# Rearranged DRAM scratch layouts for the S5 output (`yscr`) and the decode values (`vscr`), with the DMAs and semaphore counts that go with them

A Trainium2 kernel in raw Bass, reviewed for correctness before it was run.

## The reference

~~~python
import math
import jax, jax.numpy as jnp
from jax import lax
import numpy as np
D_MODEL = 1024
BATCH = 1
SEQ = 1024
DEPTH = 1
DEC_BATCH = 8
DEC_SEQ = 1
PAST_LEN = 8192
PAGE_SIZE = 128
D_MIX = D_MODEL
D_HGRN = D_MIX // 2
D_S5 = D_MIX - D_HGRN
HGRN_HEAD_DIM = 128
HGRN_HEADS = D_HGRN // HGRN_HEAD_DIM
HGRN_CHUNK = 64
S5_GROUP_CH = 16
S5_GROUPS = D_S5 // S5_GROUP_CH
S5_STATE = 64
D_FF = ((8 * D_MODEL // 3 + 127) // 128) * 128
CONV_W = 3
D_IN_PROJ = 4 * D_HGRN + D_S5
ALPHA = (2 * DEPTH) ** 0.25
BETA = (8 * DEPTH) ** -0.25
LN_EPS = 1e-5
RMS_EPS = 1e-6
F_FLOOR = 1e-20
kernel_name = "hymba_hgrn2_s5_convffn_deepnorm_step"
def layer_norm(x, g, b):
    xf = x.astype(jnp.float32)
    mu = jnp.mean(xf, axis=-1, keepdims=True)
    xc = xf - mu
    var = jnp.mean(xc * xc, axis=-1, keepdims=True)
    return (xc * lax.rsqrt(var + LN_EPS) * g.astype(jnp.float32) + b.astype(jnp.float32)).astype(x.dtype)
def hgrn2_chunked(q, log_f, k, v, s0):
    B, T, H, DK = q.shape
    DV = v.shape[-1]
    c = min(HGRN_CHUNK, T)
    n = -(-T // c)
    pad = n * c - T
    def to_chunks(a):
        a = jnp.pad(a, ((0, 0), (0, pad), (0, 0), (0, 0)))
        return a.reshape(B, n, c, H, a.shape[-1]).transpose(1, 0, 2, 3, 4)
    causal = jnp.tril(jnp.ones((c, c), dtype=bool))[None, :, :, None, None]
    def step(S, inp):
        qc, lfc, kc, vc = inp
        b = jnp.cumsum(lfc, axis=1)
        diff = b[:, :, None] - b[:, None]
        decay = jnp.where(causal, jnp.exp(jnp.where(causal, diff, 0.0)), 0.0)
        scores = jnp.einsum('bthd,btshd,bshd->btsh', qc, decay, kc)
        o = (jnp.einsum('btsh,bshe->bthe', scores, vc)
             + jnp.einsum('bthd,bhde->bthe', qc * jnp.exp(b), S))
        b_last = b[:, -1]
        S_new = (jnp.exp(b_last)[..., None] * S
                 + jnp.einsum('bshd,bshe->bhde', kc * jnp.exp(b_last[:, None] - b), vc))
        return S_new, o
    S, o = lax.scan(step, s0, (to_chunks(q), to_chunks(log_f), to_chunks(k), to_chunks(v)))
    o = o.transpose(1, 0, 2, 3, 4).reshape(B, n * c, H, DV)[:, :T]
    return o, S
def hgrn2_mixer(q, fz, iv, g, lb, norm_g, s0):
    B, T, _ = q.shape
    f32 = jnp.float32
    fz32 = fz.astype(f32)
    lb32 = lb.astype(f32)
    f = lb32 + (1.0 - lb32) * jax.nn.sigmoid(fz32)
    log_f = jnp.log(jnp.maximum(f, F_FLOOR))
    k = (1.0 - lb32) * jax.nn.sigmoid(-fz32)
    heads = lambda a: a.reshape(B, T, HGRN_HEADS, HGRN_HEAD_DIM)
    o, s_new = hgrn2_chunked(heads(q.astype(f32)), heads(log_f), heads(k),
                             heads(iv.astype(f32)), s0.astype(f32))
    o = o * lax.rsqrt(jnp.mean(o * o, axis=-1, keepdims=True) + RMS_EPS) * norm_g.astype(f32)
    o = o.reshape(B, T, D_HGRN) * jax.nn.sigmoid(g.astype(f32))
    return o, s_new
def _complex_affine_combine(e1, e2):
    a1r, a1i, b1r, b1i = e1
    a2r, a2i, b2r, b2i = e2
    return (a2r * a1r - a2i * a1i,
            a2r * a1i + a2i * a1r,
            a2r * b1r - a2i * b1i + b2r,
            a2r * b1i + a2i * b1r + b2i)
def s5_mixer(u, lam_re, lam_im, log_dt, b_re, b_im, c_re, c_im, d_skip, w_glu, h_re0, h_im0):
    B, T, _ = u.shape
    f32 = jnp.float32
    u32 = u.astype(f32)
    ug = u32.reshape(B, T, S5_GROUPS, S5_GROUP_CH)
    lr = jnp.minimum(lam_re.astype(f32), -1e-4)
    li = lam_im.astype(f32)
    dt = jnp.exp(log_dt.astype(f32))[:, None]
    mag = jnp.exp(lr * dt)
    ab_re = mag * jnp.cos(li * dt)
    ab_im = mag * jnp.sin(li * dt)
    den = lr * lr + li * li
    nr = ab_re - 1.0
    coef_re = (nr * lr + ab_im * li) / den
    coef_im = (ab_im * lr - nr * li) / den
    br = b_re.astype(f32)
    bi = b_im.astype(f32)
    bb_re = coef_re[..., None] * br - coef_im[..., None] * bi
    bb_im = coef_re[..., None] * bi + coef_im[..., None] * br
    bu_re = jnp.einsum('btgj,gpj->tbgp', ug, bb_re)
    bu_im = jnp.einsum('btgj,gpj->tbgp', ug, bb_im)
    hr = h_re0.astype(f32)
    hi = h_im0.astype(f32)
    bu_re = bu_re.at[0].add(ab_re * hr - ab_im * hi)
    bu_im = bu_im.at[0].add(ab_re * hi + ab_im * hr)
    a_re = jnp.broadcast_to(ab_re, (T, 1, S5_GROUPS, S5_STATE))
    a_im = jnp.broadcast_to(ab_im, (T, 1, S5_GROUPS, S5_STATE))
    _, _, xr, xi = lax.associative_scan(_complex_affine_combine, (a_re, a_im, bu_re, bu_im), axis=0)
    y = (jnp.einsum('tbgp,gjp->btgj', xr, c_re.astype(f32))
         - jnp.einsum('tbgp,gjp->btgj', xi, c_im.astype(f32)))
    y = y.reshape(B, T, D_S5) + d_skip.astype(f32) * u32
    y = jax.nn.gelu(y, approximate=False)
    y = y * jax.nn.sigmoid(y @ w_glu.astype(f32))
    return y, xr[-1], xi[-1]
def conv_ffn(x, w_up, conv_w, conv_b, w_down, buf):
    T = x.shape[1]
    up = x @ w_up
    padded = jnp.concatenate([buf.astype(up.dtype), up], axis=1)
    h = conv_b + padded[:, 0:T] * conv_w[0]
    for j in range(1, CONV_W):
        h = h + padded[:, j:j + T] * conv_w[j]
    val, gate = jnp.split(h, 2, axis=-1)
    out = (jax.nn.silu(gate) * val) @ w_down
    return out, padded[:, -(CONV_W - 1):]
def trunk(x, s_hgrn, s_re, s_im, buf, params):
    (w_in, lb_logits, hgrn_norm_g, lam_re, lam_im, log_dt, b_re, b_im, c_re, c_im, d_skip,
     w_glu, w_out, ln1_g, ln1_b, w_up, conv_w, conv_b, w_down, ln2_g, ln2_b) = params
    sm = jax.nn.softmax(lb_logits.astype(jnp.float32), axis=0)
    lower_bounds = jnp.cumsum(sm, axis=0) - sm[0:1]
    new_h, new_re, new_im, new_buf = [], [], [], []
    for l in range(DEPTH):
        proj = x @ w_in[l]
        q, fz, iv, g, u = jnp.split(proj, [D_HGRN, 2 * D_HGRN, 3 * D_HGRN, 4 * D_HGRN], axis=-1)
        o_a, sa = hgrn2_mixer(q, fz, iv, g, lower_bounds[l], hgrn_norm_g[l], s_hgrn[l])
        o_b, sr, si = s5_mixer(u, lam_re[l], lam_im[l], log_dt[l], b_re[l], b_im[l],
                               c_re[l], c_im[l], d_skip[l], w_glu[l], s_re[l], s_im[l])
        mix = jnp.concatenate([o_a.astype(x.dtype), o_b.astype(x.dtype)], axis=-1) @ w_out[l]
        x = layer_norm(ALPHA * x + mix, ln1_g[l], ln1_b[l])
        ff, nb = conv_ffn(x, w_up[l], conv_w[l], conv_b[l], w_down[l], buf[l])
        x = layer_norm(ALPHA * x + ff, ln2_g[l], ln2_b[l])
        new_h.append(sa)
        new_re.append(sr)
        new_im.append(si)
        new_buf.append(nb)
    return x, jnp.stack(new_h), jnp.stack(new_re), jnp.stack(new_im), jnp.stack(new_buf)
def setup_inputs(seed: int = 0) -> dict:
    key = jax.random.key(seed)
    ks = jax.random.split(key, 32)
    f32 = jnp.float32
    nrm = lambda k, shape, s: jax.random.normal(k, shape, f32) * s
    lam_im_base = math.pi * jnp.arange(S5_STATE, dtype=f32)
    return {
        "x_prompt": nrm(ks[0], (BATCH, SEQ, D_MODEL), 1.0),
        "x_sample": nrm(ks[1], (DEC_BATCH, DEC_SEQ, D_MODEL), 1.0),
        "state_hgrn": nrm(ks[2], (DEPTH, DEC_BATCH, HGRN_HEADS, HGRN_HEAD_DIM, HGRN_HEAD_DIM), 0.5),
        "state_s5_re": nrm(ks[3], (DEPTH, DEC_BATCH, S5_GROUPS, S5_STATE), 0.5),
        "state_s5_im": nrm(ks[4], (DEPTH, DEC_BATCH, S5_GROUPS, S5_STATE), 0.5),
        "cache_ffn_conv": nrm(ks[5], (DEPTH, DEC_BATCH, CONV_W - 1, 2 * D_FF), 1.0),
        "w_in": nrm(ks[6], (DEPTH, D_MODEL, D_IN_PROJ), D_MODEL ** -0.5),
        "hgrn_lb_logits": nrm(ks[7], (DEPTH, D_HGRN), 0.1),
        "hgrn_norm_g": 1.0 + nrm(ks[8], (DEPTH, HGRN_HEAD_DIM), 0.02),
        "s5_lambda_re": -0.5 + nrm(ks[9], (DEPTH, S5_GROUPS, S5_STATE), 0.01),
        "s5_lambda_im": lam_im_base + nrm(ks[10], (DEPTH, S5_GROUPS, S5_STATE), 0.01),
        "s5_log_dt": jax.random.uniform(ks[11], (DEPTH, S5_GROUPS), f32,
                                        math.log(0.001), math.log(0.1)),
        "s5_b_re": nrm(ks[12], (DEPTH, S5_GROUPS, S5_STATE, S5_GROUP_CH), (2 * S5_GROUP_CH) ** -0.5),
        "s5_b_im": nrm(ks[13], (DEPTH, S5_GROUPS, S5_STATE, S5_GROUP_CH), (2 * S5_GROUP_CH) ** -0.5),
        "s5_c_re": nrm(ks[14], (DEPTH, S5_GROUPS, S5_GROUP_CH, S5_STATE), (2 * S5_STATE) ** -0.5),
        "s5_c_im": nrm(ks[15], (DEPTH, S5_GROUPS, S5_GROUP_CH, S5_STATE), (2 * S5_STATE) ** -0.5),
        "s5_d": nrm(ks[16], (DEPTH, D_S5), 1.0),
        "w_glu": nrm(ks[17], (DEPTH, D_S5, D_S5), D_S5 ** -0.5),
        "w_out": nrm(ks[18], (DEPTH, D_MIX, D_MODEL), BETA * D_MIX ** -0.5),
        "ln1_g": 1.0 + nrm(ks[19], (DEPTH, D_MODEL), 0.02),
        "ln1_b": nrm(ks[20], (DEPTH, D_MODEL), 0.01),
        "w_ffn_up": nrm(ks[21], (DEPTH, D_MODEL, 2 * D_FF), D_MODEL ** -0.5),
        "ffn_conv_w": nrm(ks[22], (DEPTH, CONV_W, 2 * D_FF), CONV_W ** -0.5),
        "ffn_conv_b": nrm(ks[23], (DEPTH, 2 * D_FF), 0.01),
        "w_ffn_down": nrm(ks[24], (DEPTH, D_FF, D_MODEL), BETA * D_FF ** -0.5),
        "ln2_g": 1.0 + nrm(ks[25], (DEPTH, D_MODEL), 0.02),
        "ln2_b": nrm(ks[26], (DEPTH, D_MODEL), 0.01),
    }
def reference(x_prompt, x_sample, state_hgrn, state_s5_re, state_s5_im, cache_ffn_conv,
              w_in, hgrn_lb_logits, hgrn_norm_g, s5_lambda_re, s5_lambda_im, s5_log_dt,
              s5_b_re, s5_b_im, s5_c_re, s5_c_im, s5_d, w_glu, w_out, ln1_g, ln1_b,
              w_ffn_up, ffn_conv_w, ffn_conv_b, w_ffn_down, ln2_g, ln2_b):
    params = (w_in, hgrn_lb_logits, hgrn_norm_g, s5_lambda_re, s5_lambda_im, s5_log_dt,
              s5_b_re, s5_b_im, s5_c_re, s5_c_im, s5_d, w_glu, w_out, ln1_g, ln1_b,
              w_ffn_up, ffn_conv_w, ffn_conv_b, w_ffn_down, ln2_g, ln2_b)
    bp = x_prompt.shape[0]
    f32 = jnp.float32
    zero_h = jnp.zeros((DEPTH, bp, HGRN_HEADS, HGRN_HEAD_DIM, HGRN_HEAD_DIM), f32)
    zero_s = jnp.zeros((DEPTH, bp, S5_GROUPS, S5_STATE), f32)
    zero_buf = jnp.zeros((DEPTH, bp, CONV_W - 1, 2 * D_FF), x_prompt.dtype)
    y_prompt, h_p, re_p, im_p, buf_p = trunk(x_prompt, zero_h, zero_s, zero_s, zero_buf, params)
    y_sample, h_s, re_s, im_s, buf_s = trunk(x_sample, state_hgrn, state_s5_re, state_s5_im,
                                             cache_ffn_conv, params)
    return (y_prompt, y_sample, h_p, re_p, im_p, buf_p, h_s, re_s, im_s, buf_s)
_drawn_inputs = setup_inputs
def setup_inputs(seed=0):
    import zlib
    import numpy as np
    out = dict(_drawn_inputs(seed))
    spreads = {}
    factors = {'hgrn_norm_g': 8.0,
     's5_lambda_re': 4.075,
     'ln1_g': 2.715,
     'ln1_b': 5.65,
     'ffn_conv_b': 8.0,
     'ln2_g': 2.804,
     'ln2_b': 5.605}
    for name, (base, spread) in spreads.items():
        noise = np.random.default_rng([zlib.crc32(name.encode()), seed]).standard_normal(out[name].shape)
        drawn = base * np.exp(spread * noise) if base else spread * noise
        out[name] = __import__('jax').numpy.asarray(drawn.astype(out[name].dtype))
    for name, factor in factors.items():
        out[name] = (out[name] * factor).astype(out[name].dtype)
    return out
~~~

## The kernel before

This version passed the check below.

Parts that the change does not touch are left out, as marked.

~~~python
import concourse.bass as bass
from concourse import mybir
from contextlib import ExitStack
F32 = mybir.dt.float32
F32R = mybir.dt.float32r
ALU = mybir.AluOpType
ACT = mybir.ActivationFunctionType
P = 128
D = 1024
KD = D // P
TP = 1024
NS = 8
T = TP + NS
NB = 3
CW = T // NB
HEADS = 4
CH = 128
NC = TP // CH
FF = 2816
JT = FF // P
G = 32
GC = G // HEADS
PR = GC // 2
SS = 64
L = 8
NL = TP // L
UC = NS + NL + NS
HC = NS + 1 + NL
ALPHA = 2.0 ** 0.25
LN_EPS = 1e-5
RMS_EPS = 1e-6
F_FLOOR = 1e-20
PARTS = [(0, 4), (4, 4), (8, 4), (12, 4), (16, 6)]
NK = max(n for _, n in PARTS[:-1])
QW = T // 4
# ... lines 36 to 38 left out
INV_TWO_PI = 0.15915494309189535
ROUND = 12582912.0
PI_SAFE = 3.1415925
U_N, F_N, GLU_N, OUT_N, FFN_N = 0, 4, 16, 20, 22
Y_GROUPS = [(0, 2, 4), (1, 3, 5), (6,), (7,)]
LEVELS = [1, 2, 4, 8, 16, 32, 64]
LAST = [(m, b) for m in range(2) for b in range(NB)] + [(m, b) for b in range(NB) for m in range(2, KD)]
HELD = 2 * NB
ACT_LEVEL = 6
HB = CH // 2
SB = CH // 4
LAST_BANKS = [3 * m + b for m, b in LAST[:HELD]]
SQ_SLOTS = 6
LOW_AFTER = 2
OUTS = [(m, b) for b in range(NB) for m in range(2, KD)]
AHEAD = [*range(HEADS, KD), *range(HEADS - 1)]
def unit_of(kind, h):
    return F_N + 3 * h + kind
DIRECT = (14, 15)
# ... lines 58 to 63 left out
PART = 1.32
Z_AFTER = {1: "z", 2: "zh", 3: "zl"}
LO_BEGIN, LO_END = 11, OUT_N + 2
LO_AFTER = 2
X_BUFS = 6
START = (3, 2)
WARM = 10
# ... lines 71 to 77 left out
SLOTS = [
# ... lines 79 to 83 left out
TAIL = "kt 1 kv 2 o save rload wh2 wl2 2 ms0 1 ms1 1 f30 m30 ms2 1 f31 l30 m31 f32 ahead p30 l31 m32 wh3 l32 p31 p32"
# ... lines 85 to 223 left out
ORDER = order()
# ... lines 225 to 242 left out
USES = bank_uses()
AHEAD_BANK = USES[("ms", HEADS - 1, 1)][0]
def out_bank(i):
    return i % 6 if i else 6 + AHEAD_BANK
KH = KD // 2
HW = KH * P
PLAIN = 2
COMBOS = ("A11", "S3", "S2", "S1", "A12", "S4", "A22")
PREPARED = COMBOS
SUMS = ("S3", "S2", "S1", "S4")
GROUPS = [("P10", "A11"), ("P11", "A11"), ("P70", "S3"), ("P60", "S2"), ("P61", "S2"), ("P71", "S3"), ("P50", "S1"),
          ("P51", "S1"), ("P20", "A12"), ("P21", "A12"), ("P30", "S4"), ("P31", "S4"), ("P40", "A22"), ("P41", "A22")]
PIECES = ("P10", "P11", "U20", "U21", "U40", "U41", "C120", "C121")
T_SUMS = ("T10", "T30", "T20", "T40", "T11", "T31", "T21", "T41")
T_PARTS = ("T30", "T20", "T21", "T31", "T10", "T11", "T40", "T41")
STAGE = (0, 1, 2, 3, 0, 1, 2, 3)
MIXES = ("C220", "C221", "C110", "C111", "C210", "C211")
# ... lines 260 to 264 left out
STAGES = stages()
# ... lines 266 to 272 left out
JOBS = [w for st in STAGES[1:] for w in weights_of(st)]
HI_COUNT = {w: i + 1 for i, w in enumerate(JOBS)}
LO_COUNT = {w: i + 1 for kinds in (("combo",), ("tile", "down", "last")) for i, w in enumerate(w for w in JOBS if w[0] in kinds)}
SUM_COUNT = {("combo", j, x): len(SUMS) * (j - PLAIN) + i + 1 for j in range(PLAIN, JT) for i, x in enumerate(SUMS)}
# ... lines 277 to 294 left out
LOAD = load_numbers()
# ... lines 296 to 302 left out
def slot_users():
    before, user = {}, {}
    for st in STAGES:
        for w in weights_of(st):
            if w[0] == "last" and w[2] >= 2:
                continue
# ... lines 309 to 312 left out
BEFORE = slot_users()
# ... lines 314 to 331 left out
def layer(nc, xT, w_units, w_v, w_glu, w_out, w_up, w_dn, s5q, s5p, dskip, lbl, normg, lnp, convp, s0, cache_old,
          yT, hp, s5st, cache_new, hs, cache_row0):
    ctx = ExitStack()
    with ctx:
        def sb(name, shape, dt=F32, c=ctx):
            return c.enter_context(nc.sbuf_tensor(name, shape, dt))
        def sem(name):
            return ctx.enter_context(nc.semaphore(name))
        XH, XL = sb("XH", [P, KD, T], F32R), sb("XL", [P, KD, T], F32R)
# ... lines 341 to 343 left out
        WS = [sb(f"WS{i}", [P, KD * P], F32, p0) for i in range(2)]
# ... lines 345 to 352 left out
        psum = ctx.enter_context(nc.psum_tensor("psum", [P, 8, 512], F32))
        ph1 = ExitStack()
        masks = sb("masks", [P, ACT_LEVEL, SB], mybir.dt.int8, ph1)
        V, Vs = sb("V", [P, NC, 512], F32, ph1), sb("Vs", [P, P], F32, ph1)
        st = [sb(f"st{i}", [P, GC * (NS + NL)], F32, ph1) for i in range(3)]
        pa = ExitStack()
        WVH, WVL = sb("WVH", [P, KD, 512], F32R, pa), sb("WVL", [P, KD, 512], F32R, pa)
        U = sb("U", [P, GC, UC], F32, pa)
        TM = sb("TM", [P, GC, P], F32, pa)
        BT = [sb(f"BT{i}", [P, PR, P], F32, pa) for i in range(2)]
        prm = [sb(f"prm{i}", [P, 320], F32, pa) for i in range(2)]
        lam = sb("lam", [P, 3, G // 2], F32, pa)
        CA = [sb(f"CA{i}", [P, PR, L + 1, 16], F32, pa) for i in range(2)]
        E = sb("E", [P, 2, PR, NL], F32, pa)
        PW = sb("PW", [P, 2, G // 2, L + 1], F32, pa)
# ... lines 368 to 370 left out
        XS = sb("XS", [P, KD, NS], F32, pa)
        KS = sb("KS", [P, 2, P], F32, pa)
        pm = ExitStack()
        wide_masks = sb("wide_masks", [P, ACT_LEVEL, P], mybir.dt.int8, pm)
        pm.close()
        Ysb = sb("Ysb", [P, GC, NS + NL], F32, pa)
        dk = sb("dk", [P, HEADS, 2], F32, pa)
        eye16 = sb("eye16", [P, 16], F32, pa)
# ... lines 379 to 382 left out
        WB = [H5[i][:, :, NS + 1:NS + 1 + NL] for i in range(2)]
# ... lines 384 to 393 left out
        FZ, Q, SG, QK, DP, SC = ([even[x], odd[x]] for x in ("FZ", "Q", "SG", "QK", "DP", "SC"))
        QP, K = [x[:, 0:TP] for x in QK], [x[:, TP:TP + T] for x in QK]
        KTQ = sb("KTQ", [P, T], F32, pb)
        KT = KTQ[:, 0:TP].rearrange("p (c n) -> p c n", c=NC)
        DG = sb("DG", [P, NC, SB], F32, pb)
        S_all = sb("S_all", [P, NC + 1, P], F32, pb)
        S0 = sb("S0", [P, NS, P], F32, pb)
        O = sb("O", [P, T], F32, pb)
        VB = sb("VB", [P, NS, P], F32, pb)
        ybuf = sb("ybuf", [P, GC * (NS + NL)], F32, pb)
        sgm = sb("sgm", [P, T], F32, pb)
        zb = [x[:, 0:T] for x in (sgm, *st)]
        ys = [x[:, :].rearrange("p (t n) -> p n t", t=L) for x in (*st, ybuf)]
        pb.close()
        ph1.close()
        p2 = ExitStack()
        TR = sb("TR", [P, KD, T], F32R, p2)
        p2.close()
        R = sb("R", [P, KD, T])
        p2 = ExitStack()
        WOR = [sb(f"WOR{m}", [P, KD * P], F32, p2) for m in range(2, KD)]
        p2.close()
        p2 = ExitStack()
        WOL = [sb(f"WOL{m}", [P, KD * P], F32R, p2) for m in range(2, KD)]
        WOH = [sb(f"WOH{m}", [P, KD * P], F32R, p2) for m in range(2, KD)]
        p2.close()
        AH, AL = sb("AH", [P, NK, T], F32R), sb("AL", [P, NK, T], F32R)
        TH = sb("TH", [P, 4, KH, QW], F32R)
        RS = sb("RS", [P, T])
        sqacc = RS[:, 0:2 * CW].rearrange("p (i n) -> p i n", i=2)
        wh += [sb(f"wh{i}", [P, KD * P], F32R) for i in range(2, 4)]
        p2 = ExitStack()
        WS += [sb(f"WS{i}", [P, KD * P], F32, p2) for i in range(2, 4)]
        p2.close()
        wl += [sb(f"wl{i}", [P, KD * P], F32R) for i in range(2, 4)]
        ub = [sb(f"ub{i}", [P, 2 + T]) for i in range(2)]
        hb = [sb(f"hb{i}", [P, T]) for i in range(2)]
        cp = [sb(f"cp{i}", [P, 20]) for i in range(2)]
        uscr = nc.dram_tensor("uscr", [HEADS, P, T], F32).ap()
        fscr = nc.dram_tensor("fscr", [3 * HEADS, P, T], F32).ap()
        yscr = nc.dram_tensor("yscr", [HEADS, P, GC * (NS + NL)], F32).ap()
        kscr = nc.dram_tensor("kscr", [HEADS, 32, PR, 2 * P], F32).ap()
        vscr = nc.dram_tensor("vscr", [NS, 512], F32).ap()
        oscr = nc.dram_tensor("oscr", [HEADS, P, T], F32).ap()
        rscr = nc.dram_tensor("rscr", [KD, P, T], F32).ap()
        def sems(names):
            return (sem(x) for x in names.split())
        def two(name):
            return [sem(f"{name}{i}") for i in range(2)]
        loaded = two("loaded")
        hi_done, lo_done = sems("hi_done lo_done")
        mm_done = sem("mm_done")
        evac = two("evac")
        fill, free = two("fill"), two("free")
        act_own, dve_own, pool_own = sems("act_own dve_own pool_own")
        small_in, consts, dconsts, lbd, lbe = sems("small_in consts dconsts lbd lbe")
        xs_in, ks_out = sem("xs_in"), sem("ks_out")
        row_in = [sem(f"row_in{i}") for i in range(KD)]
        w0_in, w0_hi, w0_lo = sems("w0_in w0_hi w0_lo")
        x_hi, x_lo = sems("x_hi x_lo")
        wv_hi, wv_lo, x_used = sems("wv_hi wv_lo x_used")
        st_out = [sem(f"st_out{i}") for i in range(3)]
        prm_in, (lam_in, u_in, t_in) = two("prm_in"), sems("lam_in u_in t_in")
        p_dt, p_e, p_ang, p_sin, wb_ready, ca_ready, k_ready = sems("p_dt p_e p_ang p_sin wb_ready ca_ready k_ready")
        h5_ready, ys_out, s5_full, s5_out = sems("h5_ready ys_out s5_full s5_out")
        fq_in, (sg_in, s0_in, hp_saved, hs_saved) = two("fq_in"), sems("sg_in s0_in hp_saved hs_saved")
        sig_done, sg_done, kf_ready, qp_ready, lv_ready = sems("sig_done sg_done kf_ready qp_ready lv_ready")
        sf_ready, sq_ready, rms_e, o_full, o_out = sems("sf_ready sq_ready rms_e o_full o_out")
        vs_out, vb_in, sn_ready = sems("vs_out vb_in sn_ready")
        dg_used = sem("dg_used")
        ab_rows_in = [sem(f"ab_rows_in{i}") for i in range(HEADS)]
        g_hi, g_lo = sems("g_hi g_lo")
        z_ready, z_hi, z_lo, m_hi, m_lo = sems("z_ready z_hi z_lo m_hi m_lo")
        stage_in = [sem(f"stage_in{m}") for m in range(KD - 2)]
        wo_hi, wo_lo, out_done, out_evac = sems("wo_hi wo_lo out_done out_evac")
        acc1, mean1, xc1, sq1, sq1_low, sq_high = sems("acc1 mean1 xc1 sq1 sq1_low sq_high")
        sq1_all, sq2_all = sems("sq1_all sq2_all")
        var1, rstd1, t1, x1_hi, x1_lo, y_out = sems("var1 rstd1 t1 x1_hi x1_lo y_out")
# ... lines 472 to 488 left out
        v_all = V[:, :, :].rearrange("p c n -> p (c n)")
        xb = [x[:, 0:T] for x in st] + [v_all[:, T * i:T * i + T] for i in range(X_BUFS - 3)]
        half_w = slice(0, KD * P // 2), slice(KD * P // 2, KD * P)
        def b3(ap):
            return ap.rearrange("p (b n) -> p b n", b=NB)
        def evacuated(n):
            return evac[n % 2], n // 2 + 1
# ... lines 496 to 579 left out
        def _(sp):
# ... lines 581 to 588 left out
            def store_unit(n):
                sp.wait_ge(*evacuated(n))
                dst = uscr[n] if n < F_N else fscr[n - F_N]
                sp.dma_start(dst, st[n % 3][:, 0:T]).then_inc(st_out[n % 3], 16)
            def load_u(c):
                sp.wait_ge(st_out[c % 3], 16 * (c // 3 + 1))
# ... lines 595 to 621 left out
            load_weights(2, 0, w_units[2], KD * P)
            sp.wait_ge(x_lo, X_BUFS)
            for k in range(KD):
                if k == X_BUFS:
                    sp.wait_ge(x_lo, KD)
                sp.dma_start(V[:, k, :], w_v[k]).then_inc(row_in[k], 16)
            sp.dma_start(XS[:, :, :], xT[:, :, TP:T].rearrange("k p n -> p k n")).then_inc(xs_in, 16)
            sp.dma_start(cache_row0, cache_old[:, 1, :]).then_inc(y_out, 16)
            for step in ORDER:
                kind, c = step[0], step[1]
                if kind == "unit":
                    if c < DIRECT[0]:
                        store_unit(c)
                    if c + 3 < FFN_N:
                        src, width = static_source(c + 3)
                        load_weights(c + 3, (c + 3) % 2, src, width)
                elif kind == "s5_prep" and 0 < c < HEADS - 1:
                    sp.wait_ge(s5_full, c)
                    sp.dma_start(prm[(c + 1) % 2][:, :], s5p[c + 1]).then_inc(prm_in[(c + 1) % 2], 16)
                elif kind == "s5_k":
                    load_u(c)
                elif kind == "s5_d" and step[2] == 0:
                    sp.wait_ge(k_ready, 2 * (c + 1))
                    sp.dma_start(kscr[c].rearrange("x r n -> r x n"), KS[:, :, :].rearrange("p q n -> p (q n)")).then_inc(ks_out, 16)
                    if c:
                        sp.wait_ge(*filled(("s5_y", c - 1, 3)))
                    sp.wait_ge(ks_out, 16 * (c + 1))
                    v = kscr[c].rearrange("x r (q n) -> x (r q) n", q=2)
                    for s in range(L):
                        sp.dma_start(TM[16 * (7 - s):16 * (8 - s), :, 16 * s:P], v[0:16, :, 0:P - 16 * s]).then_inc(t_in, 16)
                elif kind == "s5_y" and step[2] == 2:
                    sp.wait_ge(s5_full, c + 1)
                    sp.dma_start(s5st[c], s5o[:, :, :, :]).then_inc(s5_out, 16)
                    sp.wait_ge(*freed(("s5_y", c, 3)))
                    sp.wait_ge(*freed(("s5_y", c, 2)))
                    sp.dma_start(yscr[c], Ysb[:, :, :].rearrange("p g n -> p (g n)")).then_inc(ys_out, 16)
                elif kind == "hp_load":
                    if c == 0:
                        sp.wait_ge(*filled(("values", NC - 1, "")))
                    elif c >= 2:
                        sp.wait_ge(*filled(("o", c - 2, "s")))
                    for i, dst in enumerate((FZ, Q)):
                        n = unit_of(i, c)
                        if n not in DIRECT:
                            sp.wait_ge(*stored(n % 3, n + 1))
                            sp.dma_start(dst[c % 2][:, :], fscr[n - F_N]).then_inc(fq_in[c % 2], 16)
                    if c:
                        n = unit_of(2, c - 1)
                        if c >= 3:
                            sp.wait_ge(o_full, NB * (c - 2))
                        sp.wait_ge(*stored(n % 3, n + 1))
                        sp.dma_start(SG[(c - 1) % 2][:, :], fscr[n - F_N]).then_inc(sg_in, 16)
                elif kind == "values" and c == NC:
                    sp.wait_ge(*freed((kind, c, "")))
                    for j in range(4):
                        sp.dma_start(vscr[:, P * j:P * j + P], Vs[32 * j:32 * j + NS, :]).then_inc(vs_out, 16)
                elif kind == "s0_load":
                    if c == 0:
                        sp.wait_ge(ys_out, 16 * HEADS)
                        sp.wait_ge(s5_out, 16 * HEADS)
                    else:
                        sp.wait_ge(hs_saved, 16 * c)
                        sp.wait_ge(*filled(("o", c - 1, "s")))
                    sp.dma_start(S0[:, :, :], s0[:, c].rearrange("b d e -> d b e")).then_inc(s0_in, 16)
                    if c:
                        sp.wait_ge(sn_ready, c)
                    else:
                        sp.wait_ge(vs_out, 64)
                    sp.dma_start(VB[:, :, :], vscr[:, c * P:(c + 1) * P].partition_broadcast(P)).then_inc(vb_in, 16)
                elif kind == "save":
                    sp.wait_ge(sn_ready, c + 1)
                    sp.dma_start(hs[:, c].rearrange("b d e -> d b e"), S0[:, :, :]).then_inc(hs_saved, 16)
                    sp.wait_ge(*freed(("kv", c, 1)))
                    sp.dma_start(hp[c], S_all[:, NC, :]).then_inc(hp_saved, 16)
                elif kind == "fin" and step[2] == NB - 1 and c < HEADS - 1:
                    sp.wait_ge(o_full, NB * (c + 1))
                    sp.dma_start(oscr[c], O[:, :]).then_inc(o_out, 16)
                elif kind == "y_load":
                    if c < 3:
                        sp.wait_ge(*stored(c, DIRECT[0]))
                    v = yscr[c].rearrange("(t j) (g n) -> j g t n", j=16, g=GC)
                    for g in range(GC):
                        sp.dma_start((*st, ybuf)[c][16 * g:16 * g + 16, :].rearrange("p (t n) -> p t n", t=L), v[:, g]).then_inc(ab_rows_in[c], 16)
                elif kind == "mix_load":
                    sp.wait_ge(z_lo, c + 1)
                    sp.wait_ge(o_out, 16 * (c + 1))
                    sp.dma_start(zb[c], oscr[c]).then_inc(ab_rows_in[c], 16)
                elif kind == "out_load":
                    sp.wait_ge(o_full, NB * (HEADS - 1))
                    sp.wait_ge(*filled(("o", HEADS - 2, "s")))
                    for m in range(2, KD):
                        sp.dma_start(WOR[m - 2][:, :], w_out[m]).then_inc(stage_in[m - 2], 16)
                elif kind == "res_load":
                    sp.wait_ge(*filled(("o", HEADS - 1, "s")))
                    sp.wait_ge(m_lo, HEADS - 1)
                    sp.wait_ge(z_lo, HEADS)
                    for m in range(KD):
                        sp.dma_start(R[:, m, :], xT[m]).then_inc(row_in[m], 16)
            def raw_used(kind, j, x):
                if kind == "up" and j == 0:
                    sp.wait_ge(lo_done, FFN_N + x + 1)
                elif kind == "up" and j < PLAIN:
                    sp.wait_ge(*low_done(("tile", j, x)))
                elif kind == "up":
                    sp.wait_ge(*low_done(("combo", j, ("A12", "A22")[x])))
                    sp.wait_ge(w_sum, SUM_COUNT["combo", j, ("S4", "S1")[x]])
                else:
                    sp.wait_ge(*low_done((kind, j, x)))
            by_load = {n: w for w, n in LOAD.items()}
            def weights_in(w):
                kind, j, x = w
                n = LOAD[w]
                raw_used(*by_load[n - 2])
                if kind == "up":
                    src, width = w_up[2 * j + x], KD * P
                else:
                    j0, nk = PARTS[j]
                    src, width = w_dn[x, :, j0 * P:(j0 + nk) * P], nk * P
# ... lines 740 to 835 left out
        def _(act):
# ... lines 837 to 866 left out
            for step in ORDER:
                kind, c = step[0], step[1]
                if kind == "unit":
# ... lines 870 to 873 left out
                    if c < GLU_N:
# ... lines 875 to 880 left out
                        else:
                            if c >= 3:
                                act.wait_ge(st_out[c % 3], 16 * (c // 3))
                            else:
                                act.wait_ge(x_lo, KD)
                            dst = st[c % 3][:, 0:T]
                        if c < F_N:
                            for b in range(NB):
                                nn = min(CW, TP - b * CW) // L
                                me(act.activation(dst[:, 0:TP].rearrange("p (t n) -> p n t", t=L)[:, 43 * b:43 * b + nn, :],
                                                  psum[:, 3 * s + b, 0:nn * L].rearrange("p (n t) -> p n t", t=L), ACT.Copy))
                            me(act.activation(dst[:, TP:T], psum[:, 3 * s + 2, CW - NS:CW], ACT.Copy), evacuated(c))
                        elif c == DIRECT[1]:
                            me(act.activation(b3(dst), banks(s), ACT.Sigmoid), evacuated(c))
                            held["exp_and_ln"] = False
                        else:
                            me(act.activation(b3(dst), banks(s), ACT.Copy), evacuated(c))
                    elif c < OUT_N:
                        m = c - GLU_N
                        if m:
                            act.wait_ge(z_ready, m)
                        else:
                            act.wait_ge(g_lo, HEADS)
                        me(act.activation(b3(zb[m]), banks(s), ACT.Sigmoid), evacuated(c))
                        held["exp_and_ln"] = False
                    if act_unit:
                        split_hi(c + 2, h + 2, s, static_source(c + 2)[1])
                elif kind == "out_hi":
                    out_hi(c)
                elif kind == "zh":
                    act.wait_ge(z_ready, c + 1)
                    me(act.activation(XH[:, HEADS + c, :], zb[c], ACT.Copy), z_hi)
                elif kind == "values":
                    ps, fr = use((kind, c, ""))
                    me(act.activation(V[:, c, :] if c < NC else Vs[:, :], ps if c < NC else ps[:, 0:P], ACT.Copy), fr)
                elif kind == "s5_w":
                    for i in (step[2],):
                        ps, fr = use((kind, c, i))
                        me(act.activation(BT[i][:, :, :], ps.rearrange("p (r n) -> p r n", r=PR), ACT.Copy), fr)
                elif kind == "s5_y":
                    if c and step[2] == 0:
                        act.wait_ge(ys_out, 16 * c)
                    for q in (step[2], step[2] + 1):
                        ps, fr = use((kind, c, q))
                        gs = Y_GROUPS[q]
                        me(act.activation(Ysb[:, gs[0]:gs[-1] + 1:2, :], ps[:, 0:len(gs) * (NS + NL)].rearrange(
                            "p (g n) -> p g n", n=NS + NL), ACT.Gelu), fr)
                elif kind == "hp_sig":
                    act.wait_ge(fq_in[c % 2], (32, 32, 64, 48)[c])
                    if c == HEADS - 1:
                        act.wait_ge(*evacuated(DIRECT[0]))
                    fz = FZ[c % 2]
                    held["exp_and_ln"] = False
                    me(act.activation(K[c % 2][:, :], fz[:, :], ACT.Sigmoid, scale=-1.0))
                    me.sync()
                    me(act.activation(fz[:, :], fz[:, :], ACT.Sigmoid), sig_done)
                    if c:
                        act.wait_ge(sg_in, 16 * c)
                        g = SG[(c - 1) % 2]
                        me(act.activation(g[:, :], g[:, :], ACT.Sigmoid), sg_done)
                elif kind == "s0_scale":
                    act.wait_ge(s0_in, 16 * (c + 1))
                    act.wait_ge(qp_ready, c + 1)
                    for b in range(NS):
                        me(act.activation(S0[:, b, :], S0[:, b, :], ACT.Copy, scale=FZ[c % 2][:, TP + b:TP + b + 1]),
                           sf_ready if b == NS - 1 else None)
                elif kind == "level" and step[2] >= ACT_LEVEL:
                    l = step[2]
                    hh = LEVELS[l - 1]
                    ps, fr = use(step)
                    act.wait_ge(lv_ready, len(LEVELS) * c + l)
                    sc = SC[c % 2]
                    if l == ACT_LEVEL:
                        act.wait_ge(*freed(("level", c, ACT_LEVEL - 1)))
                        for j in range(CH // SB):
                            k = block_of(j)
                            me(act.activation(sc[k, :, k], DG[k, :, :], ACT.Copy), dg_used if j == CH // SB - 1 else None)
                    x = ps[:, 0:NC * hh].rearrange("p (c x) -> p c x", x=hh)
                    for k in range(0, CH, 2 * hh):
                        me(act.activation(sc[k:k + hh, :, k + hh:k + 2 * hh], x[k:k + hh], ACT.Copy), fr if k + 2 * hh == CH else None)
                elif kind == "kt":
                    if c:
                        act.wait_ge(o_full, NB * c)
                    for b in range(2):
                        ps, fr = use((kind, c, b))
                        me(act.activation(KT[:, 4 * b:4 * b + 4, :], ps.rearrange("p (c n) -> p c n", c=4), ACT.Copy), fr)
                elif kind == "o":
                    if c:
                        act.wait_ge(o_out, 16 * c)
                    for b in range(2):
                        ps, fr = use((kind, c, b))
                        me(act.activation(O[:, 512 * b:512 * b + 512], ps, ACT.Copy), fr)
                    ps, fr = use((kind, c, "s"))
                    me(act.activation(O[:, TP:T], ps[:, 0:NS], ACT.Copy), fr)
                    me.sync()
                    for b in range(NB):
                        me(act.activation(KTQ[:, blk(b)], O[:, blk(b)], ACT.Square), sq_ready)
                    exp_and_ln()
                    held["exp_and_ln"] = True
                elif kind == "ms":
                    b = step[2]
                    if not held["exp_and_ln"]:
                        exp_and_ln()
                        held["exp_and_ln"] = True
                    ps, fr = use(step)
                    me(act.activation(KTQ[:, blk(b)], ps[:, 0:CW], ACT.Ln, bias=eps_rms[:, :]), fr)
                    me.sync()
                    me(act.activation(KTQ[:, blk(b)], KTQ[:, blk(b)], ACT.Exp, scale=-0.5), rms_e)
                elif kind == "gelu":
                    act.wait_ge(ab_rows_in[c], 16 * GC)
                    if c == 0:
                        act.wait_ge(x_used, 1)
                    me(act.activation(XH[:, c, 0:TP].rearrange("p (n t) -> p n t", t=L), ys[c][:, NS:NS + NL, :], ACT.Copy))
                    me(act.activation(XH[:, c, TP:T], ys[c][:, 0:NS, 0], ACT.Copy), g_hi)
                elif kind == "mix":
                    act.wait_ge(mm_done, OUT_N)
                    if c < HEADS - 1:
                        act.wait_ge(ab_rows_in[c], 16 * (GC + 1))
                        me(act.activation(XH[:, c, :], zb[c], ACT.Copy), m_hi)
                    else:
                        b = step[2]
                        act.wait_ge(o_full, NB * c + b + 1)
                        me(act.activation(XH[:, c, blk(b)], O[:, blk(b)], ACT.Copy), m_hi)
                elif kind == "wv":
                    for k in range(KD):
                        act.wait_ge(row_in[k], 32)
                        me(act.activation(WVH[:, k, :], V[:, k, :], ACT.Copy), wv_hi)
                elif kind == "s5_param":
                    act.wait_ge(lam_in, 16)
                    me(act.activation(sm[:, 0, :], lam[:, 2, :], ACT.Exp), p_dt)
                    act.wait_ge(p_e, 1)
                    me(act.activation(sm[:, 2, :], sm[:, 1, :], ACT.Exp))
                    me(act.activation(sm[:, 3, :], sm[:, 1, :], ACT.Exp, scale=float(L)))
                    act.wait_ge(p_ang, 1)
                    me(act.activation(sm[:, 6:8, :], sm[:, 4:6, :], ACT.Sin), p_sin)
            def square_used(n):
                b, m = n // KD, n % KD
                return (sq1_low, 4 * b + max(m, 1)) if m < 5 else (sq_high, 2 * b + max(m - 5, 1))
            def hi(w):
                kind, j, x = w
                for u in BEFORE[w]:
                    if u == ("tile", 0, 0) or u == ("tile", 0, 1):
                        act.wait_ge(mm_done, FFN_N + u[2] + 1)
                    else:
                        act.wait_ge(*used(u))
                if kind == "combo" and x[0] == "A":
                    act.wait_ge(*in_raw(LOAD["up", j, int(x[1]) - 1]))
                    dst, src = half(wh, slot(j, x)), raw_half(x)
                elif kind == "combo":
                    act.wait_ge(w_sum, SUM_COUNT[w])
                    i = slot(j, x)
                    dst, src = half(wh, i), half(WS, i)
                elif kind == "tile":
# ... lines 1034 to 1238 left out
        @block.gpsimd
        def _(pool):
            me = Lane(pool, pool_own)
            def split_lo(n, slot, width):
                pool.wait_ge(hi_done, n + 1)
                me(pool.tensor_tensor(wl[slot][:, 0:width], raw[slot][:, 0:width], wh[slot][:, 0:width].bitcast(F32), ALU.subtract), lo_done)
            me(pool.memset(ident[:, :], 0.0))
            me.sync()
            me(pool.affine_select(out=ident[:, :], in_=ident[:, :], compare_op=ALU.not_equal, fill=1.0, base=0,
                                  pattern=[[-1, P]], channel_multiplier=1))
            me(pool.memset(U[:, :, :], 0.0))
            me(pool.memset(TM[:, :, :], 0.0))
            me(pool.memset(H5[0][:, :, :], 0.0))
            me(pool.memset(H5[1][:, :, :], 0.0))
            me(pool.memset(wide_masks[:, :, :], 0.0))
            me.sync()
            me(pool.affine_select(out=wide_masks[:, 0, :], in_=wide_masks[:, 0, :], compare_op=ALU.not_equal, fill=1.0, base=0,
                                  pattern=[[-1, P]], channel_multiplier=1))
            for l, hh in enumerate(LEVELS[:ACT_LEVEL - 1]):
                v = wide_masks[:, l + 1, :].rearrange("p (b two x) -> p b two x", two=2, x=hh)[:, :, 1, :]
                me(pool.memset(v, 1.0))
                me.sync()
                me(pool.affine_select(out=v, in_=v, compare_op=ALU.is_ge, fill=0.0, base=0,
                                      pattern=[[-2 * hh, P // (2 * hh)], [0, hh]], channel_multiplier=1))
                me.sync()
                me(pool.affine_select(out=v, in_=v, compare_op=ALU.is_ge, fill=0.0, base=hh - 1,
                                      pattern=[[2 * hh, P // (2 * hh)], [0, hh]], channel_multiplier=-1),
                   consts if l == ACT_LEVEL - 2 else None)
            for step in ORDER:
                kind, c = step[0], step[1]
                if kind == "unit" and c + 2 < LO_BEGIN:
                    if c == 0:
                        pool.wait_ge(lo_done, 2)
                    split_lo(c + 2, c % 2, static_source(c + 2)[1] if c + 2 < FFN_N else KD * P)
                elif kind == "hp_a" and step[1:] == (0, 0):
                    pool.wait_ge(ys_out, 16 * HEADS)
                    pool.wait_ge(s5_out, 16 * HEADS)
                    me(pool.memset(SC[0][:, :, :], 0.0))
                    me(pool.memset(SC[1][:, :, :], 0.0))
                    me(pool.memset(DG[:, :, :], 0.0))
                    me(pool.memset(S_all[:, 0, :], 0.0), consts)
            def add_squares_x1(b, m):
                pool.wait_ge(sq1, KD * b + m + 1)
                if m > 1:
                    pool.wait_ge(sq1_low, 4 * b + m - 1)
                a = sqacc[:, 0, :]
                pool.tensor_tensor(a, square(KD * b) if m == 1 else a, square(KD * b + m), ALU.add).then_inc(sq1_low, 1)
            for b in range(NB):
                acc = hb[1][:, blk(b)]
                top = KD - 1 if b < NB - 1 else KD - 2
                for m in range(1, top + 1):
                    if m > 1:
                        pool.wait_ge(out_evac, (KD - 2) * b + m - 1)
                        me.sync(summed)
                    elif b == 0:
                        pool.wait_ge(*evacuated(OUT_N))
                        pool.wait_ge(*evacuated(OUT_N + 1))
                    summed = me(pool.tensor_tensor(acc, R[:, 0, blk(b)] if m == 1 else acc, R[:, m, blk(b)], ALU.add),
                                acc1 if m == top else None)
                    if b and m == 2:
                        for k in range(1, 5):
                            add_squares_x1(b - 1, k)
                        pool.wait_ge(sq1_low, 4 * b)
                        pool.wait_ge(sq_high, 2 * b)
                        pool.tensor_tensor(sqacc[:, 0, :], sqacc[:, 0, :], sqacc[:, 1, :], ALU.add).then_inc(sq1_all, 1)
            for k in range(1, 5):
                add_squares_x1(NB - 1, k)
            def lo(w):
                kind, j, x = w
                pool.wait_ge(w_hi, HI_COUNT[w])
                if kind == "tile":
# ... lines 1310 to 1784 left out
        def _(dve):
            me = Lane(dve, dve_own)
            TT, TS, STT = dve.tensor_tensor, dve.tensor_scalar, dve.scalar_tensor_tensor
# ... lines 1788 to 1936 left out
            def s5_d(c):
# ... lines 1938 to 1992 left out
                me.sync()
            def halves(ap, hh):
                v = ap[:, 0:TP].rearrange("p (b two x) -> p b two x", two=2, x=hh)
                return v[:, :, 0, :], v[:, :, 1, :]
            def hp_a(h, stage):
# ... lines 1998 to 2051 left out
            def vb(h):
                dve.wait_ge(sf_ready, h + 1)
                dve.wait_ge(vb_in, 16 * (h + 1))
                for k in range(NS):
                    me(STT(S0[:, k, :], VB[:, k, :], K[h % 2][:, TP + k:TP + k + 1], S0[:, k, :], ALU.mult, ALU.add),
                       sn_ready if k == NS - 1 else None)
            def fin(h, b):
# ... lines 2059 to 2402 left out
_OUTS = [((KD, P, T), "yT"), ((HEADS, P, P), "hp"), ((HEADS, P, 2, PR, NS + 1), "s5st"),
# ... lines 2404 to 2434 left out
def kernel(**inputs):
# ... lines 2436 to 2440 left out
    args = [nc.dram_tensor(f"in_{k}", a.shape, F32, kind="ExternalInput").ap() for k, a in arrays.items()]
    args += [nc.dram_tensor(f"out_{k}", shape, F32, kind="ExternalOutput").ap() for shape, k in _OUTS]
# ... lines 2443 to 2455 left out
~~~

## The change

The change moves the S5 output permutation from the load side to the store side. Eight stores per head now place `Ysb` in `yscr` in final row order, so `y_load` becomes one contiguous 128-partition DMA instead of eight 16-partition ones. `vscr` becomes head-major, so each head's decode values form one contiguous row that a single broadcast DMA copies into `VB`. The waits on `ys_out` and `ab_rows_in` are rescaled to the new number of DMAs.

~~~diff
--- before.py
+++ after.py
@@ -432,9 +432,9 @@
         uscr = nc.dram_tensor("uscr", [HEADS, P, T], F32).ap()
         fscr = nc.dram_tensor("fscr", [3 * HEADS, P, T], F32).ap()
         yscr = nc.dram_tensor("yscr", [HEADS, P, GC * (NS + NL)], F32).ap()
         kscr = nc.dram_tensor("kscr", [HEADS, 32, PR, 2 * P], F32).ap()
-        vscr = nc.dram_tensor("vscr", [NS, 512], F32).ap()
+        vscr = nc.dram_tensor("vscr", [HEADS, NS * P], F32).ap()
         oscr = nc.dram_tensor("oscr", [HEADS, P, T], F32).ap()
         rscr = nc.dram_tensor("rscr", [KD, P, T], F32).ap()
         def sems(names):
             return (sem(x) for x in names.split())
@@ -653,9 +653,11 @@
                     sp.wait_ge(s5_full, c + 1)
                     sp.dma_start(s5st[c], s5o[:, :, :, :]).then_inc(s5_out, 16)
                     sp.wait_ge(*freed(("s5_y", c, 3)))
                     sp.wait_ge(*freed(("s5_y", c, 2)))
-                    sp.dma_start(yscr[c], Ysb[:, :, :].rearrange("p g n -> p (g n)")).then_inc(ys_out, 16)
+                    v = yscr[c].rearrange("(g j) (t n) -> t j g n", g=GC, t=L)
+                    for t in range(L):
+                        sp.dma_start(v[t], Ysb[16 * t:16 * t + 16, :, :]).then_inc(ys_out, 16)
                 elif kind == "hp_load":
                     if c == 0:
                         sp.wait_ge(*filled(("values", NC - 1, "")))
                     elif c >= 2:
@@ -673,12 +675,12 @@
                         sp.dma_start(SG[(c - 1) % 2][:, :], fscr[n - F_N]).then_inc(sg_in, 16)
                 elif kind == "values" and c == NC:
                     sp.wait_ge(*freed((kind, c, "")))
                     for j in range(4):
-                        sp.dma_start(vscr[:, P * j:P * j + P], Vs[32 * j:32 * j + NS, :]).then_inc(vs_out, 16)
+                        sp.dma_start(vscr[j].rearrange("(b e) -> b e", b=NS), Vs[32 * j:32 * j + NS, :]).then_inc(vs_out, 16)
                 elif kind == "s0_load":
                     if c == 0:
-                        sp.wait_ge(ys_out, 16 * HEADS)
+                        sp.wait_ge(ys_out, 16 * L * HEADS)
                         sp.wait_ge(s5_out, 16 * HEADS)
                     else:
                         sp.wait_ge(hs_saved, 16 * c)
                         sp.wait_ge(*filled(("o", c - 1, "s")))
@@ -686,9 +688,9 @@
                     if c:
                         sp.wait_ge(sn_ready, c)
                     else:
                         sp.wait_ge(vs_out, 64)
-                    sp.dma_start(VB[:, :, :], vscr[:, c * P:(c + 1) * P].partition_broadcast(P)).then_inc(vb_in, 16)
+                    sp.dma_start(VB[:, :, :].rearrange("p b e -> p (b e)"), vscr[c].partition_broadcast(P)).then_inc(vb_in, 16)
                 elif kind == "save":
                     sp.wait_ge(sn_ready, c + 1)
                     sp.dma_start(hs[:, c].rearrange("b d e -> d b e"), S0[:, :, :]).then_inc(hs_saved, 16)
                     sp.wait_ge(*freed(("kv", c, 1)))
@@ -698,11 +700,9 @@
                     sp.dma_start(oscr[c], O[:, :]).then_inc(o_out, 16)
                 elif kind == "y_load":
                     if c < 3:
                         sp.wait_ge(*stored(c, DIRECT[0]))
-                    v = yscr[c].rearrange("(t j) (g n) -> j g t n", j=16, g=GC)
-                    for g in range(GC):
-                        sp.dma_start((*st, ybuf)[c][16 * g:16 * g + 16, :].rearrange("p (t n) -> p t n", t=L), v[:, g]).then_inc(ab_rows_in[c], 16)
+                    sp.dma_start((*st, ybuf)[c][:, :], yscr[c]).then_inc(ab_rows_in[c], 16)
                 elif kind == "mix_load":
                     sp.wait_ge(z_lo, c + 1)
                     sp.wait_ge(o_out, 16 * (c + 1))
                     sp.dma_start(zb[c], oscr[c]).then_inc(ab_rows_in[c], 16)
@@ -918,9 +918,9 @@
                         ps, fr = use((kind, c, i))
                         me(act.activation(BT[i][:, :, :], ps.rearrange("p (r n) -> p r n", r=PR), ACT.Copy), fr)
                 elif kind == "s5_y":
                     if c and step[2] == 0:
-                        act.wait_ge(ys_out, 16 * c)
+                        act.wait_ge(ys_out, 16 * L * c)
                     for q in (step[2], step[2] + 1):
                         ps, fr = use((kind, c, q))
                         gs = Y_GROUPS[q]
                         me(act.activation(Ysb[:, gs[0]:gs[-1] + 1:2, :], ps[:, 0:len(gs) * (NS + NL)].rearrange(
@@ -986,17 +986,17 @@
                     me(act.activation(KTQ[:, blk(b)], ps[:, 0:CW], ACT.Ln, bias=eps_rms[:, :]), fr)
                     me.sync()
                     me(act.activation(KTQ[:, blk(b)], KTQ[:, blk(b)], ACT.Exp, scale=-0.5), rms_e)
                 elif kind == "gelu":
-                    act.wait_ge(ab_rows_in[c], 16 * GC)
+                    act.wait_ge(ab_rows_in[c], 16)
                     if c == 0:
                         act.wait_ge(x_used, 1)
                     me(act.activation(XH[:, c, 0:TP].rearrange("p (n t) -> p n t", t=L), ys[c][:, NS:NS + NL, :], ACT.Copy))
                     me(act.activation(XH[:, c, TP:T], ys[c][:, 0:NS, 0], ACT.Copy), g_hi)
                 elif kind == "mix":
                     act.wait_ge(mm_done, OUT_N)
                     if c < HEADS - 1:
-                        act.wait_ge(ab_rows_in[c], 16 * (GC + 1))
+                        act.wait_ge(ab_rows_in[c], 32)
                         me(act.activation(XH[:, c, :], zb[c], ACT.Copy), m_hi)
                     else:
                         b = step[2]
                         act.wait_ge(o_full, NB * c + b + 1)
@@ -1270,9 +1270,9 @@
                     if c == 0:
                         pool.wait_ge(lo_done, 2)
                     split_lo(c + 2, c % 2, static_source(c + 2)[1] if c + 2 < FFN_N else KD * P)
                 elif kind == "hp_a" and step[1:] == (0, 0):
-                    pool.wait_ge(ys_out, 16 * HEADS)
+                    pool.wait_ge(ys_out, 16 * L * HEADS)
                     pool.wait_ge(s5_out, 16 * HEADS)
                     me(pool.memset(SC[0][:, :, :], 0.0))
                     me(pool.memset(SC[1][:, :, :], 0.0))
                     me(pool.memset(DG[:, :, :], 0.0))
~~~

## The check

The check is the build for the chip, then a run in the instruction-level simulator with its race detector on. The run must end, and the outputs must be finite and agree with the reference within bounds. The ways it can end:

A. it passes
B. a data race: two accesses to the same memory (SBUF, PSUM or DRAM) that nothing orders, a PSUM bank conflict among them
C. a semaphore race: a wait that different increments can meet, or an increment or clear that is not ordered with a wait and can change what the wait sees
D. deadlock or hang: instructions wait on each other for ever, whether the build finds the cycle, the simulator stops, or the run times out
E. NaN or inf turns up in an output or on the way
F. wrong values: finite, but they differ from the reference by more than the check allows
G. a read of memory that was never written or still holds another tile's data, or an access out of bounds
H. the build refuses the kernel: no space, an operand or instruction that the hardware rules do not allow, or a check of the builder such as low-precision accumulation
I. the chip stops the program with an error

## The review, before the run

**`yscr` layout.** The old store put `Ysb[16t+j, g, n]` at row `16t+j`, column `136g+n`. The old load moved it to partition `16g+j`, column `136t+n`.
- The new view `"(g j) (t n) -> t j g n"` with g=8 and t=8 infers j=16 from 128 and n=136 from 1088.
- `v[t]` is [16, 8, 136] with element strides 1088, 17408 and 1. It matches `Ysb[16 * t:16 * t + 16, :, :]`.
- Element (16t+j, g, n) lands at row 16g+j, column 136t+n. A straight copy into `(*st, ybuf)[c][:, :]`, which is [128, 1088], gives the same image as before.
- The eight stores write disjoint 136-column bands that cover all 1088 columns and 128 rows, so nothing is left unwritten. The old `vscr` stores were also unordered, column-interleaved DRAM writes, and they passed.

**`ys_out` counts.** Each head adds 8 × 16 = 128, for a total of 512.
- ACT waits for `16 * L * c` before it overwrites `Ysb`. At that point exactly 8c stores have been issued, because head c's stores wait on `freed(("s5_y", c, 3))`, which ACT signals later. No later increment can meet the wait early.
- SP at `s0_load` 0 and Pool at `hp_a` (0, 0) wait for 512, the full total. No partial count is used, which agrees with the Trainium skill's DMA page: only the full count means that the data has landed.
- `y_load` has no `ys_out` wait of its own, before or after. It depends on the earlier full-total waits, and those are rescaled.

**`ab_rows_in[c]` counts.** `y_load` now adds 16 and `mix_load` adds a second 16.
- `gelu` waits for 16 and `mix` waits for 32 when c < 3. Head 3's mix uses `o_full`.
- `mix_load` waits for `z_lo` ≥ c+1, which comes after `gelu` c, so its increment cannot satisfy the `gelu` wait. A `gelu` wait left at 128 would have hung, but it was changed.

**`vscr`.** `vscr[j]` has 1024 elements, and `"(b e) -> b e"` with b=8 gives [8, 128]. This matches `Vs[32 * j:32 * j + NS, :]`.
- The load reads position `b*128+e` of row c into flattened `VB[:, b, e]`, which is the value the old slice gave.
- Four stores give `vs_out` 64, and SP waits for 64 before the first broadcast. Later loads follow in SP order.
- `VB` reuse is still guarded by `sn_ready`. DVE still reads `VB[:, k, :]`, and `vb_in` is still one DMA per head, matching `16 * (h + 1)`.

**Build rules.**
- The stores have at most three dimensions and a contiguous last dimension. SBUF partitions come from dim 0 only, as the SBUF page of the Trainium skill requires.
- `partition_broadcast` now sees a 1-D access pattern. It previously prepended a dimension to a 2-D one, so [128, 1024] is the natural result.
- The flattened `VB` is contiguous in each partition.

**Buffer reuse.** `y_load` into `st[0..2]` keeps its `stored(c, DIRECT[0])` wait, and `ybuf` keeps its place in SP order. Later buffers that may overlay `Ysb` depend on the same `ys_out` edges, now at 512 in the Pool and SP waits shown. Any transitive ordering through `s0_in` or `consts` keeps its shape.

**Numerics.** Only data movement changes. No arithmetic or dtype is altered.

**Least trusted place.** A wait on `ys_out` or `ab_rows_in` in an omitted part, notably DVE, would be the weak point. A stale `16 * HEADS` = 64 would pass after half of head 0's stores and race with `Ysb` reuse. A stale `16 * GC` = 128 on `ab_rows_in` would never be met. Every wait that is visible has been converted, and the consumers in view (`gelu`, `mix`, `s5_y`, `s0_load`, Pool `hp_a`) account for all the uses the data flow needs.

Chances: A 87%, B 4%, C 1%, D 3%, E 0.5%, F 1.5%, G 1%, H 1.5%, I 0.5%.

Forecast: A

## The result

The version passed the check. It also gave the right result on a Trainium2 chip.

## Which parts matter

Each of these was run through the same check:

- the change without its part at lines 657 to 680 (from `sp.dma_start(yscr[c], Ysb[:, :, :].rearrange("p g n -> p (g n)")).then`) of the kernel before: was refused by the build ("AssertionError: in_.size() = 1024, out.size() = 512 in_.shape = (8, 128), out.shape = (4, 128) /   line 2441, in kernel: layer(nc, *args) /   line 579, in layer: @block.sync")
- the change without its part at lines 690 to 690 (from `sp.dma_start(VB[:, :, :], vscr[:, c * P:(c + 1) * P].partition_broadca`) of the kernel before: was refused by the build ("AssertionError: in_.size() = 65536, out.size() = 131072 in_.shape = (128, 4, 128), out.shape = (128, 8, 128) /   line 2443, in kernel: layer(nc, *args) /   line 579, in layer: @block.sync")
- the change without its part at lines 702 to 922 (from `v = yscr[c].rearrange("(t j) (g n) -> j g t n", j=16, g=GC)`) of the kernel before: failed with a semaphore race ("SemaphoreRace: Activation (I-1387) waits for semaphore $176 ab_rows_in0 >= 16, which can be met by SP (I-331) (incremented it to 16) and also by SP (I-338) (incremented it to 128): on hardware the wait may pass after either.")

## Why

The change holds because each scratch buffer's writer and reader were moved together, and the wait counts on `ys_out` and `ab_rows_in` with them; the `vscr` counts did not need to change. The full version passed the check and gave the right result on the chip. Three runs with a part left out failed.

**`yscr` layout.** The stores use `yscr[c].rearrange("(g j) (t n) -> t j g n", g=GC, t=L)`.
- With 128 rows and 1088 columns this infers j = 16 and n = 136.
- Source element (16t+j, g, n) of `Ysb` lands at row 16g+j, column 136t+n. The old load put the same element in the same place on chip.
- The plain load `sp.dma_start((*st, ybuf)[c][:, :], yscr[c])` therefore gives `gelu` the same image.
- Swapping `g` and `t` on one side of that pattern's arrow keeps every size, since both are 8, so the shapes alone would not catch it. It would give wrong finite values (not run).

**`ab_rows_in`.** Each of heads 0 to 2 now receives 16 from `y_load` and 16 from `mix_load`.
- The waits are 16 in `gelu` and 32 in `mix`. Only the single load can meet the first.
- The third run restored the eight loads and the old `s5_y` wait, and kept `act.wait_ge(ab_rows_in[c], 16)`.
- The tool found that the wait on `ab_rows_in0 >= 16` "can be met by SP (I-331) (incremented it to 16) and also by SP (I-338) (incremented it to 128)". Those two numbers are seven apart, which fits the eight loads.
- `gelu` reads all 128 partitions, and one old load fills 16 of them. The old loads would also have permuted already permuted rows, but the race was reported first.

**`ys_out`.** Eight stores of 16 make 128 per head and 512 in all.
- ACT waits for `16 * L * c` before it writes `Ysb` again. SP issues head c's stores after `freed(("s5_y", c, 3))`, which ACT signals later than that wait. The count is therefore everything issued so far.
- `s0_load` and Pool's `hp_a` wait for the full 512.
- A wait left at `16 * c` is 16 for head 1, which is what the first of head 0's eight stores adds alone. That slip alone was not run. In the third run it was present, but only the `ab_rows_in0` message is shown.

**`vscr`.** The tensor is now [4, 1024].
- Each `vscr[j]` splits into [8, 128], and the load flattens `VB` to [128, 1024]. Position 128b+e holds value e of sequence b, as before.
- The first run restored the old stores among other lines. The build refused it with "in_.shape = (8, 128), out.shape = (4, 128)".
- The second run restored the old load and was refused with "in_.shape = (128, 4, 128), out.shape = (128, 8, 128)".
- Four stores still make `vs_out` 64, and SP waits for 64 before the first load of `VB`.

**What stays open.** The first run also restored the single `yscr` store and the old `s0_load` wait, but the build stopped on the `vscr` shapes. It says nothing about those two. The `gelu`, `mix` and Pool waits were not left unchanged in any of these runs. Nothing shown measures speed.

## On a chip

This version was run on a Trainium2 chip and gave the right result, so the simulator pass is backed there. A right result on the chip does not by itself show that every DMA ordering holds under other timing. That rests on the full-count waits in the code and on the Trainium skill's DMA page, which says that only the full count means all the data has landed.

## The review in hindsight

The forecast of A was right. The deciding steps were the index trace of `yscr` to row 16g+j, column 136t+n, and the recount of `ys_out` and `ab_rows_in` at every visible wait.

The claim that `mix_load`'s "increment cannot satisfy the `gelu` wait" is what the semaphore race check needs, and the pass agrees with it. The third run shows the other side: with eight loads behind a wait of 16, the tool reports a race.

The review worked out a mismatch in each direction: a stale 64 on `ys_out` would pass early and race, and a stale 128 on `ab_rows_in` would never be met. It did not name the pairing that the third run built, a wait of 16 over eight loads. That pairing is not in the change reviewed, and it is the early-pass fault on the other semaphore. Its caution about waits in lines left out was reasonable, and the pass closes it.

## What to carry to other kernels

When one DMA becomes several, or several become one, recount every wait on that semaphore and ask which increments can meet each threshold. A threshold that the first of several DMAs reaches, while the others may still be in flight and can meet it too, is a race, as the run with the eight loads put back shows. When a scratch tensor changes layout, trace an element whose indices all differ from source to reader, because equal dimension sizes can hide a swap. The build refused the size mismatches here, but a permutation of equal sizes need not be refused.
